# A change to a kernel

A Trainium2 kernel in raw Bass. Each change is traced through the code before it is run; then its result is given, and at the end why.

## The inputs

From the reference program:

~~~python
D_MODEL = 1024
BATCH = 1
SEQ = 512
DEPTH = 1
DEC_BATCH = 1
DEC_SEQ = 64
PAST_LEN = 256
CHUNK = 64
Q_BLOCK = 128
N_MEM = 256
FOX_HEADS = 8
FOX_HEAD_DIM = 64
FOX_WIDTH = FOX_HEADS * FOX_HEAD_DIM
MLA_HEADS = 8
MLA_NOPE_DIM = 64
MLA_ROPE_DIM = 32
MLA_V_DIM = 64
MLA_WIDTH = MLA_HEADS * MLA_V_DIM
MLA_Q_RANK = 384
MLA_KV_RANK = 256
MIX_WIDTH = FOX_WIDTH + MLA_WIDTH
MEM_HEADS = 4
MEM_HEAD_DIM = 128
MEM_WIDTH = MEM_HEADS * MEM_HEAD_DIM
D_FF = -(-8 * D_MODEL // (3 * 256)) * 256
ROPE_THETA = 10000.0
RMS_EPS = 1e-6
FORGET_BIAS_INIT = 3.0
FOX_SCALE = FOX_HEAD_DIM ** -0.5
MLA_SCALE = (MLA_NOPE_DIM + MLA_ROPE_DIM) ** -0.5
MEM_SCALE = MEM_HEAD_DIM ** -0.5
IN_SPLITS = (FOX_WIDTH, FOX_WIDTH, FOX_WIDTH, FOX_HEADS, MLA_Q_RANK, MLA_KV_RANK, MLA_ROPE_DIM)
IN_WIDTH = 3 * FOX_WIDTH + FOX_HEADS + MLA_Q_RANK + MLA_KV_RANK + MLA_ROPE_DIM
kernel_name = "hybrid_fox_mla_streaming_step"
~~~

The reference program's inputs, by name, type and shape:

~~~text
x_prompt: float32 [1, 512, 1024]
x_sample: float32 [1, 64, 1024]
mem_prompt: float32 [1, 256, 1024]
cache_fox_k: float32 [1, 1, 256, 8, 64]
cache_fox_v: float32 [1, 1, 256, 8, 64]
cache_fox_logf: float32 [1, 1, 256, 8]
cache_mla_ckv: float32 [1, 1, 256, 256]
cache_mla_kr: float32 [1, 1, 256, 32]
cache_mem_k: float32 [1, 1, 256, 4, 128]
cache_mem_v: float32 [1, 1, 256, 4, 128]
g_mix: float32 [1, 1024]
w_in: float32 [1, 1024, 2216]
b_f: float32 [1, 8]
g_cq: float32 [1, 384]
w_uq: float32 [1, 384, 768]
g_ckv: float32 [1, 256]
w_ukv: float32 [1, 256, 1024]
g_fox_out: float32 [1, 512]
g_mla_out: float32 [1, 512]
w_o: float32 [1, 1024, 1024]
g_mem_src: float32 [1, 1024]
w_mk: float32 [1, 1024, 512]
w_mv: float32 [1, 1024, 512]
g_mem: float32 [1, 1024]
w_mq: float32 [1, 1024, 512]
w_mo: float32 [1, 512, 1024]
g_ffn: float32 [1, 1024]
w_gate: float32 [1, 1024, 2816]
w_up: float32 [1, 1024, 2816]
w_down: float32 [1, 2816, 1024]
g_final: float32 [1024]
~~~

## The kernel

This version passes the check below. Parts that the changes do not touch are left out, as marked.

~~~python
from contextlib import ExitStack
import numpy as np
import concourse.bass as bass
from concourse import mybir
F32 = mybir.dt.float32
F32R = mybir.dt.float32r
BF16 = mybir.dt.bfloat16
ALU = mybir.AluOpType
ACT = mybir.ActivationFunctionType
AX = mybir.AxisListType.X
D = 1024
TP, TS = 512, 64
T = TP + TS
HT = T // 2
PAST = 256
NK = TP + PAST + TS
H, HD = 8, 64
QR, KVR, RD = 384, 256, 32
NM, MH, MD = 256, 4, 128
# ... lines 20 to 27 left out
MLA_SCALE = (HD + RD) ** -0.5
# ... lines 29 to 32 left out
IN_W = 3 * H * HD + H + QR + KVR + RD
# ... lines 34 to 39 left out
B_UQ = B_TAIL + 8
B_UKV = B_UQ + 4
B_WO = B_UKV + 2
B_MKV = B_WO + 8
# ... lines 44 to 51 left out
C_COS = C_ROPE + T
# ... lines 53 to 56 left out
def build(nc, i_, o_, cum_dram):
    end = nc.sbuf_usable_end
    cursor = (nc.sbuf_base + 63) // 64 * 64
    def place(name, shape, dt, at):
        size = int(np.prod(shape[1:])) * (2 if dt == BF16 else 4)
        assert at + size <= end, (name, at, size, end)
        return nc.alloc_sbuf_tensor_at(name, list(shape), dt, offset=at), at + (size + 63) // 64 * 64
    xT, cursor = place("xT", [128, KT, T], F32, cursor)
# ... lines 65 to 68 left out
    rstd, cursor = place("rstd", [128, T], F32, cursor)
# ... lines 70 to 72 left out
    sqacc, cursor = place("sqacc", [128, T], F32, cursor)
    ones, cursor = place("ones", [128, 128], F32, cursor)
    tmp2, cursor = place("tmp2", [128, 2, T], F32, cursor)
    hbase = cursor
    hhi, cursor = place("hhi", [128, KT, T], F32R, hbase)
    hlo, cursor = place("hlo", [128, KT, T], F32R, cursor)
    vbase = cursor
    hidhi, c = place("hidhi", [128, FT, T], F32R, vbase)
    hidlo, c = place("hidlo", [128, FT, T], F32R, c)
    yg, c = place("yg", [128, KT, T], F32, hbase)
    yout, c = place("yout", [128, 2, D], F32, c)
    qraw, c = place("qraw", [128, 4, T], F32, vbase)
    kraw, c = place("kraw", [128, 4, NK], F32, c)
# ... lines 86 to 92 left out
    cqT, c = place("cqT", [128, 3, T], F32, bslot)
    ckvT, c = place("ckvT", [128, 2, NK], F32, c)
# ... lines 95 to 97 left out
    ncum, _ = place("ncum", [8, NK], F32, c)
    probs, c = place("probs", [128, 5, 512], F32, c)
    krT, c = place("krT", [128, NK], F32, c)
    oT, cend = place("oT", [128, 8, T], F32, c)
# ... lines 102 to 107 left out
    ckr, c2 = place("ckr", [128, 2, RD], F32, c2)
    ropt, c2 = place("ropt", [128, 160], F32, c2)
    assert c2 <= cend
    maskb, c = place("maskb", [128, 2, 128], BF16, cend)
    identb, c = place("identb", [128, 128], BF16, c)
    rope, c = place("rope", [128, T], F32, c)
# ... lines 114 to 125 stand in the diff
    vm, c = place("vm", [128, 7, H * HD], F32, c)
# ... lines 127 to 135 stand in the diff
    qmh, c1 = place("qmh", [128, 2, T], F32R, vbase)
    qml, c1 = place("qml", [128, 2, T], F32R, c1)
    kmh, c1 = place("kmh", [128, 2, 512], F32R, c1)
    kml, c1 = place("kml", [128, 2, 512], F32R, c1)
    vmh, c1 = place("vmh", [128, 2, 4, 128], F32R, c1)
    vml, c1 = place("vml", [128, 2, 4, 128], F32R, c1)
# ... lines 142 to 145 left out
    mqT, c = place("mqT", [128, MH, T], F32, c)
# ... lines 147 to 149 left out
    assert c <= end
    mohi, c = place("mohi", [128, MH, T], F32R, hbase)
    molo, c = place("molo", [128, MH, T], F32R, c)
    with ExitStack() as ctx:
# ... lines 154 to 160 left out
        def two(pair):
            return ps[:, 2 * pair:2 * pair + 2, 0:HT]
# ... lines 163 to 168 left out
        w_used = sem("w_used")
# ... lines 170 to 172 left out
        s_sq, s_acc, s_ms = sem("s_sq"), sem("s_acc"), sem("s_ms")
        s_std, s_rstd = sem("s_std"), sem("s_rstd")
        s_ev = sem("s_ev")
# ... lines 176 to 181 left out
        s_tc, s_tcev = sem("s_tc"), sem("s_tcev")
        s_krl = sem("s_krl")
        s_zero, s_vz, s_out = sem("s_zero"), sem("s_vz"), sem("s_out")
        s_chi, s_clo = sem("s_chi"), sem("s_clo")
        s_qcp, s_qr = sem("s_qcp"), sem("s_qr")
        s_vmev, s_qrope = sem("s_vmev"), sem("s_qrope")
        s_krp = sem("s_krp")
# ... lines 189 to 195 left out
        def dmas(b):
            return 7 if B_UQ <= b < B_UKV else 4 if B_UKV <= b < B_WO else 1
        def loaded(b):
            return 16 * sum(dmas(x) for x in range(b % RAWS, b + 1, RAWS))
        NORMS = dict(mix=8, fox=4, mla=4, mem=8, ffn=8, fin=8)
        sq0, acc0, nth = {}, {}, {}
        for k, name in enumerate(NORMS):
            before = list(NORMS.values())[:k]
            nth[name], sq0[name], acc0[name] = k, sum(before), sum(before) + k
        E_QK, E_UQ, E_UKV, E_WO, E_MQ, E_MO, E_DOWN = 0, 8, 16, 20, 28, 32, 40
# ... lines 206 to 210 left out
        class Attn:
            def __init__(self, name, heads):
                self.name, self.heads = name, heads
                self.mem = name == "mem"
                self.prep_a, self.prep_p = sem(f"{name}_prep_a"), sem(f"{name}_prep_p")
                self.prep_va, self.prep_vp = sem(f"{name}_prep_va"), sem(f"{name}_prep_vp")
                self.pv0 = sem(f"{name}_pv0")
                self.qk = sem(f"{name}_qk")
# ... lines 219 to 222 left out
                self.pv, self.oc, self.o = sem(f"{name}_pv"), sem(f"{name}_oc"), sem(f"{name}_o")
                if name == "fox":
# ... lines 225 to 227 left out
                if self.mem:
                    self.pthi_t, self.ptlo_t, self.q, self.k, self.v = mpth, mptl, mqT, mkT, memv
                self.p = mprobs if self.mem else probs
                self.sfree = self.mx if name == "fox" else self.ex
            def cols(self, u):
                if self.mem:
# ... lines 234 to 242 left out
            def blocks(self, u):
                return 2 if self.mem else (u + 1 if u < 4 else 3)
# ... lines 245 to 247 left out
            def kept(self, t, u):
                n = self.blocks(u)
                if self.mem:
# ... lines 251 to 257 left out
        FOX, MLA, MEM = Attn("fox", H), Attn("mla", H), Attn("mem", MH)
        def need(eng, s, value, i=0, per=0):
            if isinstance(i, int):
                if value + per * i > 0:
                    eng.wait_ge(s, value + per * i)
            else:
                eng.wait_ge(s, i * per + value)
        small_loads = [
# ... lines 266 to 273 left out
            (rope[:, :], i_["consts"][:, C_ROPE:C_ROPE + T]),
# ... lines 275 to 290 left out
        def _(pe):
# ... lines 292 to 296 left out
            def a_block(b, kn, k0, xh, xl, pair, first, last, wait_k=None, weights=None):
                for k in range(kn):
                    if wait_k is not None:
                        pe.wait_ge(s_hlo, wait_k + k + 1)
                    for half in range(2):
                        cols = slice(half * HT, half * HT + HT)
                        w = (weights or (lambda lo, k: wv(b, lo, kn, 128)[:, k, :]))
                        mm = product(ps[:, 2 * pair + half, 0:HT], b, ((w(0, k), w(1, k)),
                                     (xh[:, k0 + k, cols], xl[:, k0 + k, cols])),
                                     first and k == 0, last and k == kn - 1)
                return mm
            def mean_square(name):
                pe.wait_ge(s_acc, acc0[name] + 1 + NORMS[name])
                for half in range(2):
                    mm = nc.tensor.matmul(ps[:, 6 + half, 0:HT], ones[:, :], sqacc[:, half * HT:half * HT + HT],
                                          start=True, stop=True)
                mm.then_inc(s_ms, 1)
# ... lines 314 to 322 left out
            def qk_body(i, first):
                for c in range(4):
                    b = B_QK + c
                    need(pe, w_lo, b + 1, i, 4)
                    need(pe, s_ev, E_QK + c - 1, i, 4)
                    a_block(b, KT, 0, hhi, hlo, c % 2, True, True,
                            N_MIX if first and c == 0 else None).then_inc(w_used, 1)
            pe.wait_ge(s_x, KT)
            mean_square("mix")
# ... lines 332 to 334 left out
            pe.wait_ge(s_rstd, nth["mix"] + 1)
# ... lines 336 to 339 left out
            def b_block(b, kn, k0, width, banks, xh, xl, cols, first, last):
                for k in range(kn):
                    for tt, bank in enumerate(banks):
                        a, n = cols(tt)
                        mm = product(ps[0:n, bank, 0:width], b,
                                     ((xh[:, k0 + k, a:a + n], xl[:, k0 + k, a:a + n]),
                                      (wv(b, 0, kn, width)[:, k, :], wv(b, 1, kn, width)[:, k, :])),
                                     first and k == 0, last and k == kn - 1)
                return mm
            tokens = lambda tt: (128 * tt, tok(tt))
            pe.wait_ge(s_ev, E_QK + 8)
            for c in range(4):
                pe.wait_ge(w_lo, B_V + c + 1)
                b_block(B_V + c, 2, 2 * c, 512, range(TT), hhi, hlo, tokens, c == 0, c == 3).then_inc(w_used, 1)
# ... lines 354 to 360 left out
            for g in range(2):
                pe.wait_ge(s_vev, TT) if g == 0 else pe.wait_ge(s_tail, TT)
                for c in range(4):
                    b = B_TAIL + 4 * g + c
                    pe.wait_ge(w_lo, b + 1)
                    b_block(b, 2, 2 * c, TG, range(TT), hhi, hlo, tokens, c == 0, c == 3).then_inc(w_used, 1)
# ... lines 367 to 385 left out
            for j in range(3):
                at = 1024 * ((j + 1) % 2)
                if j >= 1:
                    pe.wait_ge(s_tcev, j)
# ... lines 390 to 394 left out
            for j in range(3):
                at = 1024 * (j % 2)
                pe.wait_ge(s_tcev, 3 + j)
                c0, w = (H + QR + 128 * j, 128) if j < 2 else (H + QR + KVR, RD)
# ... lines 399 to 403 left out
                nc.tensor.transpose(flat[0:w, at + TP + PAST:at + NK], nat[0:TS, 4, c0:c0 + w],
                                    ident[0:TS, 0:TS]).then_inc(s_tc, 1)
            def attention(A):
                h_all = A.heads
                def scores(i, s):
                    u, c = s % 5, s // 5
                    if u == 0:
                        need(pe, A.prep_a, c + 1, i, 2)
# ... lines 412 to 414 left out
                    q = slice(128 * u, 128 * u + nq)
                    if A.mem:
                        ks = slice(0, 256) if u < 4 else slice(256, 512)
                        qt, kt = (qmh[:, c, q], qml[:, c, q]), (kmh[:, c, ks], kml[:, c, ks])
                        product(out, None, (qt, kt), True, True).then_inc(A.qk, 1)
                        return
                    ks = slice(0, A.cols(u)) if u < 4 else slice(TP, NK)
                    qt, kt = (qh[:, c, q], ql[:, c, q]), (kh[:, c, ks], kl[:, c, ks])
                    masked = A.name == "fox" or u < 4
                    mm = product(out, None, (qt, kt), True, not masked)
                    if masked:
                        n = nq
                        m = maskb[:, 0 if A.name == "fox" else 1, 0:n]
                        mm = nc.tensor.matmul(out[:, A.cols(u) - n:A.cols(u)], identb[:, 0:n], m, start=False, stop=True)
                    mm.then_inc(A.qk, 1)
                def turn(i, s):
# ... lines 431 to 433 left out
                    n = A.rows(u) if A.mem else 128
# ... lines 435 to 438 left out
                def values(i, c):
                    need(pe, A.ptlo, 5 * c + 5, i, 10)
                    need(pe, A.prep_va, c + 1, i, 2)
# ... lines 442 to 444 left out
                    for kb in range(2 if A.mem else 4):
                        for lo in range(2):
                            t = A.ptlo_t if lo else A.pthi_t
                            if A.mem:
                                rhs, out = t[:, 512 * kb:512 * kb + 512], ps[:, 5, 0:512]
                                mm = nc.tensor.matmul(out, vmh[:, hc, kb, :], rhs, start=(kb == 0 and lo == 0), stop=(kb == 1 and lo == 1))
                                if lo == 0:
                                    nc.tensor.matmul(out, vml[:, hc, kb, :], rhs, start=False, stop=False)
                            else:
                                rhs, out = t[:, 512 * kb:512 * kb + 512 - 128 * kb], ps[:, 5, 128 * kb:512]
                                mm = nc.tensor.matmul(out, vh[:, hc, kb, :], rhs, start=(kb == 0 and lo == 0), stop=(kb == 3 and lo == 1))
                        if kb == (1 if A.mem else 0):
                            mm.then_inc(A.pv0, 1)
                    n = 2 if A.mem else 3
                    at = 1024 if A.mem else 13 * 128
                    for kb in range(n):
                        for lo in range(2):
                            t = A.ptlo_t if lo else A.pthi_t
                            rhs, out = t[:, at + TS * kb:at + TS * kb + TS], ps[:, 6, 0:TS]
                            v = vmh[:, hc, 2 + kb, :] if A.mem else vh[:, hc, 4 + kb, :]
                            mm = nc.tensor.matmul(out, v, rhs, start=(kb == 0 and lo == 0), stop=(kb == n - 1 and lo == 1))
                            if A.mem and lo == 0:
                                nc.tensor.matmul(out, vml[:, hc, 2 + kb, :], rhs, start=False, stop=False)
                    mm.then_inc(A.pv, 1)
                def pair(i, first):
                    for s in range(10):
                        scores(i, s)
                        if not (first and s < 3):
                            turn(i, s - 3)
                        if s % 5 == 4 and not (first and s == 4):
                            values(i, s // 5 - 1)
                pair(0, True)
                if h_all // 2 > 2:
                    with pe.Fori(1, h_all // 2 - 1) as i:
                        pair(i, False)
                pair(h_all // 2 - 1, False)
                turn(h_all // 2, -3)
                turn(h_all // 2, -2)
                turn(h_all // 2, -1)
# ... lines 484 to 490 stand in the diff
                for c in range(2):
                    n = uq_n + c
                    if n >= 2:
                        pe.wait_ge(s_ev, E_UQ + n - 1)
                    if n == 0:
                        pe.wait_ge(s_clo, 5)
                    mm = a_block(B_UQ + j, 3, 0, cqhi, cqlo, n % 2, True, True,
                                 weights=lambda lo, k: wv(B_UQ + j, lo, 3, 256)[:, k, 128 * c:128 * c + 128])
                    if c == 0:
# ... lines 500 to 505 stand in the diff
                for q in range(2):
                    n = 2 * g + q
                    pe.wait_ge(s_ev, E_UKV + n - 1)
                    for half in range(2):
                        cols = slice(416 * half, 416 * half + 416)
                        for k in range(2):
                            w = [wv(b, lo, 2, 512)[:, k, 128 * q:128 * q + 128] for lo in range(2)]
                            mm = product(ps[:, 2 * (n % 2) + half, 0:416], b, (w, (ckvhi[:, k, cols], ckvlo[:, k, cols])),
                                         k == 0, k == 1)
                    mm.then_inc(s_qr, 1)
                for t in range(7):
                    m = 7 * g + t
# ... lines 518 to 523 stand in the diff
                                     ((ckvhi[:, k, 128 * t:128 * t + rows], ckvlo[:, k, 128 * t:128 * t + rows]), w),
                                     k == 0, k == 1)
                    mm.then_inc(w_used if t == 6 else s_mt, 1)
            pe.wait_ge(s_ev, E_UKV + 4)
            pe.wait_ge(s_vmev, 14)
            attention(MLA)
            mean_square("mla")
            def a_loop(base, e0, n0, xh, xl, kn, iters):
                def body(i, first):
                    for c in range(4):
                        need(pe, w_lo, base + c + 1, i, 4)
                        need(pe, s_ev, e0 + c - 1, i, 4)
                        a_block(base + c, kn, 0, xh, xl, c % 2, True, True,
                                n0 if first and c == 0 else None).then_inc(w_used, 1)
# ... lines 538 to 541 left out
            a_loop(B_WO, E_WO, N_OUT, hhi, hlo, KT, 2)
            for kt in range(KT):
                if kt == 0:
                    pe.wait_ge(s_memin, 16 * 3)
                    pe.wait_ge(s_ev, E_WO + 8)
# ... lines 547 to 551 left out
            mean_square("mem")
            for w in range(2):
                for c in range(4):
# ... lines 555 to 558 left out
                    elif c == 0:
                        pe.wait_ge(s_std, nth["mem"] + 1)
                    b_block(b, 2, 2 * c, 512, (4 + 2 * w, 5 + 2 * w), memT_h, memT_l, tokens, c == 0, c == 3)\
                        .then_inc(w_used, 1)
# ... lines 563 to 570 left out
            pe.wait_ge(s_ev, E_MQ + 4)
            attention(MEM)
            pe.wait_ge(MEM.o, MH)
            a_loop(B_MO, E_MO, None, mohi, molo, 4, 2)
            pe.wait_ge(s_ev, E_MO + 8)
            mean_square("ffn")
            def ffn(i, first):
                for c in range(4):
# ... lines 579 to 581 left out
                    else:
                        need(pe, s_hf, c // 2 - 1, i, 2)
                        if first and c == 3:
                            pe.wait_ge(s_std, nth["ffn"] + 1)
                    a_block(B_FF + c, KT, 0, hhi, hlo, c, True, True,
                            N_FFN if first and c == 0 else None).then_inc(w_used, 1)
# ... lines 588 to 592 left out
            def down(i, c2):
                k0 = 0
                for c, kn in enumerate(DOWN_K):
                    need(pe, w_lo, B_DOWN + 4 * c2 + c + 1, i, 8)
                    if c == 0:
                        need(pe, s_ev, E_DOWN + c2 - 1, i, 2)
                    a_block(B_DOWN + c, kn, k0, hidhi, hidlo, c2, c == 0, c == 3).then_inc(w_used, 1)
# ... lines 600 to 603 left out
            mean_square("fin")
            for tt in range(TT):
                if tt >= 2:
                    pe.wait_ge(s_yev, tt - 1)
                elif tt == 0:
                    pe.wait_ge(s_yg, KT)
                    pe.wait_ge(s_ev, E_DOWN + 8)
# ... lines 611 to 615 left out
                if tt == 0:
                    pe.wait_ge(s_rstd, nth["fin"] + 1)
# ... lines 618 to 622 left out
        def _(act):
            copy = ACT.Copy
            def split(c, i=0, per=0):
                act.wait_ge(w_load[c % RAWS], loaded(c) + i * (16 * per // RAWS) if per else loaded(c))
                need(act, w_used, c - SLOTS + 1, i, per)
                nc.scalar.activation(whi[:, c % SLOTS, :], wraw[:, c % RAWS, :], copy).then_inc(w_hi, 1)
# ... lines 629 to 632 left out
            def square(name, j, src, i=0, per=0):
                need(act, s_acc, acc0[name] + j, i, per)
                nc.scalar.activation(tmp2[:, j % 2, :], src, ACT.Square).then_inc(s_sq, 1)
            def std(name, n):
                act.wait_ge(s_ms, nth[name] + 1)
                act.wait_ge(s_const, 1)
                nc.scalar.activation(halves(rstd[:, :]), two(3), ACT.Sqrt, bias=small[:, S_EPS:S_EPS + 1],
                                     scale=1.0 / n).then_inc(s_std, 1)
# ... lines 641 to 646 stand in the diff
            act.wait_ge(s_acc, 1)
            for j in range(KT):
                act.wait_ge(s_tx, j + 1)
                nc.scalar.activation(xT[:, j, :], flat[:, 1024 * (j % 2):1024 * (j % 2) + T], copy).then_inc(s_x, 1)
                act.wait_ge(s_x, j + 1)
# ... lines 652 to 655 left out
            std("mix", D)
# ... lines 657 to 659 left out
            for tt in range(TT):
# ... lines 661 to 664 left out
                nc.scalar.activation(kout[0:n, tt % 2, :], ps[0:n, 5 + tt % 2, :], copy).then_inc(s_kout, 1)
# ... lines 666 to 679 left out
            act.wait_ge(s_std, 1)
# ... lines 681 to 692 left out
            nc.scalar.activation(ncum[:, 0:TP], ps[0:8, 5, :], copy, scale=-1.0)
            nc.scalar.activation(ncum[:, TP:NK], ps[0:8, 6, 0:NK - TP], copy, scale=-1.0).then_inc(s_ncum, 1)
            act.wait_ge(s_ncum, 1)
            act.dma_start(cum_dram, ncum[:, :]).then_inc(s_cumd, 16)
            act.wait_ge(s_logf, 1)
            lf = ropt[:, 120:160].rearrange("p (t h) -> p t h", h=H)
            with nc.allow_non_contiguous_dma(reason="rows of 8"):
                store(o_["p_fox_logf"].rearrange("(t p) n -> p t n", p=128), lf[:, 0:4, :])
                store(o_["s_fox_logf"], lf[0:TS, 4, :])
# ... lines 702 to 707 stand in the diff
                nc.scalar.activation(cqT[:, j, :], flat[:, at:at + T], copy, scale=gains[:, G_CQ + j:G_CQ + j + 1])\
                    .then_inc(s_tcev, 1)
            for j in range(3):
                act.wait_ge(s_tc, 5 + j)
                at = 1024 * (j % 2)
                if j < 2:
                    nc.scalar.activation(ckvT[:, j, :], flat[:, at:at + NK], copy).then_inc(s_tcev, 1)
                else:
                    nc.scalar.activation(krT[0:RD, :], flat[0:RD, at:at + NK], copy)
                    nc.scalar.activation(krT[64:64 + RD, :], flat[0:RD, at:at + NK], copy).then_inc(s_tcev, 1)
            store(o_["p_mla_ckv"].rearrange("(t p) n -> p t n", p=128), nat[:, 0:4, H + QR:H + QR + KVR])
# ... lines 719 to 747 stand in the diff
                    need(act, A.mx, s + 1, i, 10)
                    if A.name != "fox":
                        need(act, A.tr, s - 4, i, 10)
                    src = A.p[0:n, u, 0:w] if A.name == "fox" else A.score(s)
                    nc.scalar.activation(A.p[0:n, u, 0:w], src, ACT.Exp, bias=small[0:n, S_NMAX + u:S_NMAX + u + 1],
                                         scale=-1.0 if A.name == "fox" else 1.0,
                                         accum_out=small[0:n, S_SUM + u:S_SUM + u + 1]).then_inc(A.ex, 1)
                def turned_hi(i, s):
# ... lines 756 to 759 left out
                    if u == 1:
                        need(act, A.pv, c, i, 2)
                    nc.scalar.activation(A.kept(A.pthi_t, u), A.turned(s), copy).then_inc(A.pthi, 1)
                def out(i, c):
                    need(act, A.pv, c + 1, i, 2)
                    if A.mem:
                        nc.scalar.activation(mohi[:, 2 * i + c, :], flat[:, 5 * 512:5 * 512 + T], copy).then_inc(A.oc, 1)
                        return
                    need(act, A.o, c, i, 2)
                    nc.scalar.activation(osum[:, :], flat[64:128, 5 * 512:5 * 512 + T], copy).then_inc(A.oc, 1)
                def pair(i, first, last):
                    for s in range(10):
                        if s % 5 == 4:
                            expo(i, s)
                        if not (first and s < 4):
                            turned_hi(i, s - 4)
# ... lines 776 to 789 stand in the diff
                        pair(i, False, False)
                pair(np_ - 1, False, True)
                turned_hi(np_, -4)
                out(np_, -2)
                for s in (-3, -2, -1):
                    turned_hi(np_, s)
# ... lines 796 to 819 stand in the diff
                    rows = 128 if t < 6 else TS
# ... lines 821 to 834 stand in the diff
                square("mla", j, oT[:, 4 + j, :])
            std("mla", 512)
            act.dma_start(memn[:, :, :], i_["mem_prompt"].rearrange("(t p) n -> p t n", p=128)).then_inc(s_memin, 16)
            act.dma_start(memk[:, 2:4, :], i_["cache_mem_k"].rearrange("(t p) n -> p t n", p=128)).then_inc(s_memin, 16)
            act.dma_start(memv[:, 2:4, :], i_["cache_mem_v"].rearrange("(t p) n -> p t n", p=128)).then_inc(s_memin, 16)
            act.wait_ge(w_used, B_UKV + 2)
            for j in range(KT):
                act.wait_ge(s_onorm, j + 1)
                nc.scalar.activation(hhi[:, j, :], oT[:, j, :], copy).then_inc(s_hhi, 1)
            def update(name, base, iters, squares=True):
                act.wait_ge(s_acc, acc0[name] + 1)
                with act.Fori(0, iters) as i:
                    for c in range(4):
                        need(act, s_ev, {"mem": E_WO, "ffn": E_MO}[name] + c + 1, i, 4)
                        need(act, s_acc, acc0[name] + c, i, 4)
# ... lines 850 to 852 left out
            act.wait_ge(s_acc, acc0["mla"] + 5)
# ... lines 854 to 860 left out
            update("mem", B_WO, 2)
            act.wait_ge(s_kt, TT + KT)
            for kt in range(KT):
# ... lines 864 to 866 left out
                nc.scalar.activation(memT_h[:, kt, :], flat[:, at:at + NM], copy, scale=gains[:, G_SRC + kt:G_SRC + kt + 1])\
                    .then_inc(s_mth, 1)
            std("mem", D)
            act.wait_ge(w_used, B_WO + 8)
# ... lines 871 to 876 left out
            for m in range(MH):
                act.wait_ge(s_mkt, m + 1)
                nc.scalar.activation(mkT[:, m, :], ps[:, m, :], copy).then_inc(s_mktev, 1)
            for c in range(4):
                split(B_MQ + 4 + c)
            act.wait_ge(s_ev, E_MQ + 4)
            act.wait_ge(s_mktev, MH)
            attention(MEM)
# ... lines 885 to 887 left out
            std("ffn", D)
            act.wait_ge(s_out, 16 * N_OUT_ALL)
            assert outs[0] == N_OUT_ALL
            with act.Fori(0, FT // 2) as i:
                for f in range(2):
# ... lines 893 to 896 left out
                    nc.scalar.activation(hidhi[:, 2 * i + f, :], tmp2[:, 1, :], copy).then_inc(s_hidhi, 1)
                    split(B_FF + 5 + 2 * f, i, 4)
            act.wait_ge(s_acc, acc0["fin"] + 1)
            act.wait_ge(w_used, B_DOWN)
            def final_tile(i):
                nc.scalar.activation(yg[:, i, :], xT[:, i, :], copy, scale=gains[:, bass.ds(i + G_FIN, 1)])\
                    .then_inc(s_yg, 1)
            with act.Fori(0, 7) as i:
                for c in range(4):
                    split(B_DOWN + 4 + c, i, 4)
                need(act, s_ev, E_DOWN + 1, i, 1)
                need(act, s_acc, acc0["fin"] + 1, i, 1)
                nc.scalar.activation(tmp2[:, 0, :], xT[:, i, :], ACT.Square).then_inc(s_sq, 1)
                final_tile(i)
            act.wait_ge(s_ev, E_DOWN + 8)
            act.wait_ge(s_acc, acc0["fin"] + 8)
            nc.scalar.activation(tmp2[:, 0, :], xT[:, 7, :], ACT.Square).then_inc(s_sq, 1)
            final_tile(7)
            std("fin", D)
            act.wait_ge(s_rcol, 2)
            for tt in range(TT):
# ... lines 918 to 921 left out
                nc.scalar.activation(yout[0:n, tt % 2, :], flat[0:n, 1024 * (tt % 2):1024 * (tt % 2) + D], copy,
# ... lines 923 to 925 left out
        def _(dve):
# ... lines 927 to 929 left out
            def start_norm(name):
                need(dve, s_ms, nth[name])
                v.memset(sqacc[:, :], 0.0).then_inc(s_acc, 1)
            def accumulate(name, j, i=0, per=0, slot=None):
                need(dve, s_sq, sq0[name] + j + 1, i, per)
                need(dve, s_acc, acc0[name] + 1 + j, i, per)
                v.tensor_tensor(sqacc[:, :], sqacc[:, :], tmp2[:, j % 2 if slot is None else slot, :], ALU.add)\
                    .then_inc(s_acc, 1)
            def reciprocal_std(name):
                dve.wait_ge(s_std, nth[name] + 1)
                v.reciprocal(rstd[:, :], rstd[:, :]).then_inc(s_rstd, 1)
                dve.wait_ge(s_rstd, nth[name] + 1)
# ... lines 942 to 949 left out
            for j in range(KT):
                operand_lo(j, N_MIX, G_MIX)
                accumulate("mix", j)
            reciprocal_std("mix")
            for j in range(8):
                dve.wait_ge(w_used, B_QK + j + 1)
                if j < 4:
                    v.scalar_tensor_tensor(halves(qraw[:, j, :]), two(j % 2), FOX_SCALE, halves(rstd[:, :]),
                                           ALU.mult, ALU.mult).then_inc(s_ev, 1)
                else:
                    b, rest = 2 * (j % 2), TP - HT
                    v.tensor_tensor(kraw[:, j - 4, 0:HT], ps[:, b, 0:HT], rstd[:, 0:HT], ALU.mult)
                    v.tensor_tensor(kraw[:, j - 4, HT:TP], ps[:, b + 1, 0:rest], rstd[:, HT:TP], ALU.mult)
                    v.tensor_tensor(kraw[:, j - 4, TP + PAST:NK], ps[:, b + 1, rest:HT], rstd[:, TP:T], ALU.mult)\
                        .then_inc(s_ev, 1)
# ... lines 965 to 972 left out
            v.memset(vraw[64:128, 6, :], 0.0).then_inc(s_vz, 1)
            dve.wait_ge(w_used, B_V + 4)
# ... lines 975 to 977 left out
            for g in range(2):
                dve.wait_ge(w_used, B_TAIL + 4 * g + 4)
# ... lines 980 to 1019 left out
            v.memset(probs[0:TS, 4, 320:384], 0.0).then_inc(s_vz, 1)
            def attention(A):
                def maxima(i, s):
                    u, c = s % 5, s // 5
                    n, w = A.rows(u), A.cols(u)
                    need(dve, A.qk, s + 1, i, 10)
                    nmax = small[0:n, S_NMAX + u:S_NMAX + u + 1]
                    if A.name == "fox":
# ... lines 1028 to 1033 left out
                        v.tensor_tensor_reduce(A.p[0:n, u, 0:w], A.score(s), nck[0:n, c, at:at + w], -1.0, BIG,
# ... lines 1035 to 1052 left out
                def out(i, c):
                    need(dve, A.oc, c + 1, i, 2)
                    o = flat[:, 5 * 512:5 * 512 + T]
                    if A.mem:
# ... lines 1057 to 1059 left out
                    v.tensor_tensor(oT[64 * p:64 * p + 64, A.o0 + (i - 1 if c < 0 else i), :], o[0:64], osum[:, :], ALU.add)\
                        .then_inc(A.o, 1)
                def pair(i, first):
                    for s in range(10):
                        if not (first and s < 5):
                            turned_lo(i, s - 5)
# ... lines 1066 to 1072 stand in the diff
                if np_ > 2:
                    with dve.Fori(1, np_ - 1) as i:
                        pair(i, False)
                pair(np_ - 1, False)
                normalise(np_, -1)
                out(np_, -2)
# ... lines 1079 to 1082 left out
            def group_norm(name, o0):
                start_norm(name)
                for j in range(4):
                    accumulate(name, j)
                reciprocal_std(name)
                for j in range(4):
                    v.scalar_tensor_tensor(oT[:, o0 + j, :], oT[:, o0 + j, :], gains[:, G_OUT + o0 + j:G_OUT + o0 + j + 1],
                                           rstd[:, :], ALU.mult, ALU.mult).then_inc(s_onorm, 1)
# ... lines 1091 to 1104 stand in the diff
                a, b = slice(r0, r0 + 32), slice(r0 + 32, r0 + 64)
                pr = two(n % 2)
                v.tensor_tensor(halves(tmp2[a, 1, :]), pr[b], halves(rope[b, :]), ALU.mult)
                v.tensor_tensor(halves(qm[a, n, :]), pr[a], halves(rope[a, :]), ALU.mult).then_inc(s_ev, 1)
                dve.wait_ge(s_ev, E_UQ + n + 1)
                v.tensor_tensor(qm[a, n, :], qm[a, n, :], tmp2[a, 1, :], ALU.add).then_inc(s_qrope, 1)
            v.memset(vm[64:128, 6, :], 0.0).then_inc(s_vz, 1)
            for n in range(4):
                dve.wait_ge(s_qr, 4 + n + 1)
                b = 2 * (n % 2)
                v.tensor_copy(km[:, n, :].rearrange("p (a b) -> p a b", a=2), ps[:, b:b + 2, 0:416]).then_inc(s_ev, 1)
            reciprocal_std("fox")
# ... lines 1117 to 1119 left out
            attention(MLA)
# ... lines 1121 to 1124 left out
            def update(name, base):
                start_norm(name)
                with dve.Fori(0, 2) as i:
                    for c in range(4):
                        need(dve, w_used, base + c + 1, i, 4)
                        x = xT[:, 4 * i + c, :]
                        v.tensor_tensor(halves(x), two(c % 2), halves(x), ALU.add).then_inc(s_ev, 1)
                        accumulate(name, c, i, 4)
            update("mem", B_WO)
# ... lines 1134 to 1142 left out
            reciprocal_std("mem")
            dve.wait_ge(s_mrstd, 1)
            for w, t_ in enumerate((memk, memv)):
                dve.wait_ge(w_used, B_MKV + 4 * w + 4)
                for t in range(2):
                    v.tensor_scalar(t_[:, t, :], ps[:, 4 + 2 * w + t, :], rcol[:, 5 + t:6 + t], None, ALU.mult).then_inc(s_mkv, 1)
            for j in range(4):
                dve.wait_ge(w_used, B_MQ + j + 1)
                v.scalar_tensor_tensor(halves(mqT[:, j, :]), two(j % 2), MEM_SCALE, halves(rstd[:, :]), ALU.mult, ALU.mult)\
                    .then_inc(s_ev, 1)
            attention(MEM)
# ... lines 1154 to 1158 left out
            with dve.Fori(0, FT // 2) as i:
                for t in range(2):
                    need(dve, w_used, B_FF + 2 * t + 1, i, 4)
                    v.tensor_tensor(halves(tmp2[:, 0, :]), two(2 * t), halves(rstd[:, :]), ALU.mult).then_inc(s_gr, 1)
                    need(dve, w_used, B_FF + 2 * t + 2, i, 4)
# ... lines 1164 to 1173 left out
            def last_update(i, c):
                need(dve, w_used, B_DOWN + 4 * c + 4, i, 8)
                x = xT[:, 2 * i + c, :]
                v.tensor_tensor(halves(x), two(c), halves(x), ALU.add).then_inc(s_ev, 1)
                accumulate("fin", c, i, 2, slot=0)
# ... lines 1179 to 1184 left out
        def _(pool):
            g = nc.gpsimd
            def rest(c, i=0, per=0):
                need(pool, w_hi, c + 1, i, per)
                g.tensor_tensor(wlo[:, c % SLOTS, :], wraw[:, c % RAWS, :], whi[:, c % SLOTS, :].bitcast(F32),
                                ALU.subtract).then_inc(w_lo, 1)
            def rests(first, count):
                with pool.Fori(0, count // 4) as i:
                    for c in range(4):
                        rest(first + c, i, 4)
            def preps(A):
                def prep(i, p):
                    r = slice(64 * p, 64 * p + 64)
                    head = 2 * i + p
                    if A.mem:
                        q, k = (qml[:, p, :], A.q[:, head, :], qmh[:, p, :]), (kml[:, p, :], A.k[:, head, :], kmh[:, p, :])
                        vl, vv, vhi = vml[:, p, :, :], A.v[:, :, bass.ts(head, 128)], vmh[:, p, :, :]
                    else:
                        rq = r if A.name == "fox" else slice(0, 128)
                        q = (ql[rq, p, :], A.q[rq, i if A.name == "fox" else head, :], qh[rq, p, :])
                        k = (kl[r, p, :], A.k[r, i, :], kh[r, p, :])
                        vl, vv, vhi = vh[:, p, :, 64:128], A.v[:, :, bass.ts(head, 64)], vh[:, p, :, 0:64]
                    need(pool, A.prep_vp, p, i, 2)
                    need(pool, A.prep_a, p + 1, i, 2)
                    g.tensor_tensor(q[0], q[1], q[2].bitcast(F32), ALU.subtract).then_inc(A.prep_p, 1)
                    need(pool, A.prep_p, 2 * p + 1, i, 4)
                    g.tensor_tensor(k[0], k[1], k[2].bitcast(F32), ALU.subtract).then_inc(A.prep_p, 1)
                    need(pool, A.prep_p, 2 * p + 2, i, 4)
                    need(pool, A.prep_va, p + 1, i, 2)
                    g.tensor_tensor(vl, vv, vhi.bitcast(F32), ALU.subtract).then_inc(A.prep_vp, 1)
                for p in range(2):
                    prep(0, p)
                with pool.Fori(1, A.heads // 2) as i:
                    for p in range(2):
                        prep(i, p)
            rests(0, B_UKV)
            pool.wait_ge(w_used, B_UQ)
# ... lines 1222 to 1230 stand in the diff
            g.tensor_tensor(kl[64:64 + RD, 0, :], krT[64:64 + RD, :], kh[64:64 + RD, 0, :].bitcast(F32), ALU.subtract)\
                .then_inc(s_krl, 1)
            pool.wait_ge(s_krl, 1)
            g.tensor_tensor(kl[0:RD, 1, :], krT[0:RD, :], kh[0:RD, 1, :].bitcast(F32), ALU.subtract)\
# ... lines 1235 to 1240 stand in the diff
        @block.sync
        def _(sp):
            def slot(c, k=None, n=None):
                r = wraw[:, c % RAWS, 0:k * n]
                return r.rearrange("p (k n) -> p k n", k=k)
            def load(c, src, i=0, per=0):
# ... lines 1247 to 1254 left out
            def columns(w, first, last, base):
                for i0 in ([0] if first == 0 else []):
                    for c in range(4):
                        load(base + c, w[:, 128 * c:128 * c + 128])
                with sp.Fori(max(first, 1), last) as i:
                    for c in range(4):
                        load(base + c, w[:, bass.ds(512 * i + 128 * c, 128)], i, 4)
# ... lines 1262 to 1278 left out
            sp.wait_ge(w_used, B_UQ)
            for c in range(2):
                sp.dma_start(nck[:, c, :], cum_dram[c:c + 1, :].to_broadcast([128, NK])).then_inc(s_nck[c], 16)
            with sp.Fori(1, H // 2) as i:
                for c in range(2):
                    need(sp, FOX.mx, 5 * c - 5, i, 10)
                    sp.dma_start(nck[:, c, :], cum_dram[bass.ds(2 * i + c, 1), :].to_broadcast([128, NK]))\
                        .then_inc(s_nck[c], 16)
            for g in range(2):
                b = B_UKV + g
# ... lines 1289 to 1294 left out
            columns(i_["w_o"], 0, 2, B_WO)
# ... lines 1296 to 1300 left out
            with sp.Fori(0, FT // 2) as i:
                for c in range(4):
                    load(B_FF + c, i_["w_up" if c % 2 else "w_gate"][:, bass.ds(256 * i + 128 * (c // 2), 128)], i, 4)
            with sp.Fori(0, KT) as i:
                k0 = 0
                for c, kn in enumerate(DOWN_K):
                    load(B_DOWN + c, i_["w_down"][128 * k0:128 * (k0 + kn), bass.ds(128 * i, 128)], i, 4)
# ... lines 1308 to 1315 left out
def constants():
# ... lines 1317 to 1323 left out
    half = RD // 2
# ... lines 1325 to 1329 left out
    for r0 in (0, 64):
        c[r0:r0 + 32, C_ROPE:C_ROPE + T] = np.concatenate([cos, cos], 1).T * sc
        c[r0 + 32:r0 + 64, C_ROPE:C_ROPE + T] = np.concatenate([-sin, sin], 1).T * sc
# ... lines 1333 to 1337 left out
def kernel(x_prompt, x_sample, mem_prompt, cache_fox_k, cache_fox_v, cache_fox_logf, cache_mla_ckv, cache_mla_kr,
# ... lines 1339 to 1354 left out
    outs = dict(y_prompt=(TP, D), y_sample=(TS, D), p_fox_k=(TP, 512), p_fox_v=(TP, 512), p_fox_logf=(TP, H),
                p_mla_ckv=(TP, KVR), p_mla_kr=(TP, RD), p_mem_k=(NM, 512), p_mem_v=(NM, 512), s_fox_k=(TS, 512),
                s_fox_v=(TS, 512), s_fox_logf=(TS, H), s_mla_ckv=(TS, KVR), s_mla_kr=(TS, RD))
# ... lines 1358 to 1360 left out
    cum = nc.dram_tensor("gate_sums", (H, NK), F32, kind="Internal").ap()
# ... lines 1362 to 1372 left out
~~~

## The check

Each version is built for the chip and then run in the instruction-level simulator with its race detector on. The run must end, and the outputs must be finite and agree with the reference within bounds. A version can fail by a data race, a semaphore race, a deadlock, NaN or inf, wrong values, a read of memory that it has not written, or a refusal by the build. The simulator fills memory that was never written with NaN and refuses most reads of bytes that still belong to an earlier tile. The race detector takes semaphore waits and drains, with what follows from them, as order. Queue order serves between TensorE's matmuls and transposes, except in the row-tile case below; on another engine it does not order a compute instruction's write after an earlier compute instruction's read, whatever the distance. It also counts as data races, when nothing orders them, two engines on one PSUM bank and 32-partition quadrant, reads included; two matmuls from different row tiles of one tiling mode into one bank and quadrant; and two Pool instructions in which different Q7 cores both read or both write the same 16 partitions, the cores being counted from each operand's start partition. A wait on an engine's compute instruction covers its earlier compute instructions. Most reads of SBUF or PSUM bytes last written under another tensor's name are refused, padding included.

## Change 1, to the kernel above

~~~diff
--- before.py
+++ after.py
@@ -114,12 +114,14 @@
     osum, c = place("osum", [64, T], F32, c)
     maskf, c = place("maskf", [128, 2, 128], F32, c)
     kout, _ = place("kout", [128, 2, H * HD], F32, bslot + 13696)
-    qh, c = place("qh", [128, 2, T], F32R, hbase)
+    kh, c = place("kh", [128, 2, NK], F32R, hbase)
+    kl, c = place("kl", [128, 2, NK], F32R, c)
+    ckv_base = hbase + 2 * 3 * T * 4
+    assert c <= ckv_base
+    vh, c = place("vh", [128, 2, 7, 128], F32R, ckv_base)
+    nck, c = place("nck", [128, 2, NK], F32, c)
+    qh, c = place("qh", [128, 2, T], F32R, c)
     ql, c = place("ql", [128, 2, T], F32R, c)
-    kh, c = place("kh", [128, 2, NK], F32R, c)
-    kl, c = place("kl", [128, 2, NK], F32R, c)
-    vh, c = place("vh", [128, 2, 7, 128], F32R, c)
-    nck, c = place("nck", [128, 2, NK], F32, c)
     assert c <= vbase
     qm, c = place("qm", [128, H, T], F32, vbase)
     km, c = place("km", [128, 4, NK], F32, c)
@@ -127,9 +129,10 @@
     assert c <= bslot
     cqhi, c = place("cqhi", [128, 3, T], F32R, hbase)
     cqlo, c = place("cqlo", [128, 3, T], F32R, c)
+    assert c == ckv_base
     ckvhi, c = place("ckvhi", [128, 2, NK], F32R, c)
     ckvlo, c = place("ckvlo", [128, 2, NK], F32R, c)
-    assert c <= vbase
+    assert c <= ckv_base + 2 * 7 * 128 * 4 + 2 * NK * 4
     memT_h, c = place("memT_h", [128, KT, NM], F32R, vbase)
     memT_l, c = place("memT_l", [128, KT, NM], F32R, c)
     memn, c = place("memn", [128, 2, D], F32, c)
@@ -484,7 +487,6 @@
                 values(h_all // 2, -1)
             pe.wait_ge(s_tcev, 7)
             attention(FOX)
-            mean_square("fox")
             for j in range(4):
                 pe.wait_ge(w_lo, B_UQ + j + 1)
                 uq_n = 2 * j
@@ -500,6 +502,7 @@
                         mm.then_inc(s_qr, 1)
                     else:
                         mm.then_inc(w_used, 1)
+            mean_square("fox")
             for g in range(2):
                 b = B_UKV + g
                 pe.wait_ge(w_lo, b + 1)
@@ -518,6 +521,8 @@
                     rows = 128 if t < 6 else TS
                     if m >= 4:
                         pe.wait_ge(s_vmev, m - 3)
+                    elif m == 2:
+                        pe.wait_ge(s_std, nth["fox"] + 1)
                     for k in range(2):
                         w = [wv(b, lo, 2, 512)[:, k, 256:512] for lo in range(2)]
                         mm = product(ps[0:rows, 4 + m % 4, 0:256], b,
@@ -641,6 +646,31 @@
             def operand(j, n0, src, gain):
                 nc.scalar.activation(hhi[:, j, :], src[:, j, :], copy, scale=gains[:, gain + j:gain + j + 1])\
                     .then_inc(s_hhi, 1)
+            def prep(A, i, c, parts="qk"):
+                p = c % 2
+                need(act, A.qk, 5 * c - 5, i, 10)
+                pair = i + c // 2
+                head = 2 * i + c
+                r = slice(64 * p, 64 * p + 64)
+                if "q" in parts:
+                    if A.mem:
+                        nc.scalar.activation(qmh[:, p, :], A.q[:, head, :], copy)
+                    elif A.name == "fox":
+                        nc.scalar.activation(qh[r, p, :], A.q[r, pair, :], copy)
+                    else:
+                        nc.scalar.activation(qh[:, p, :], A.q[:, head, :], copy)
+                if "k" in parts:
+                    if A.mem:
+                        nc.scalar.activation(kmh[:, p, :], A.k[:, head, :], copy).then_inc(A.prep_a, 1)
+                    else:
+                        nc.scalar.activation(kh[r, p, :], A.k[r, pair, :], copy).then_inc(A.prep_a, 1)
+            def prep_v(A, i, c):
+                p, head = c % 2, 2 * i + c
+                need(act, A.pv, c - 1, i, 2)
+                if A.mem:
+                    nc.scalar.activation(vmh[:, p, :, :], A.v[:, :, bass.ts(head, 128)], copy).then_inc(A.prep_va, 1)
+                else:
+                    nc.scalar.activation(vh[:, p, :, 0:64], A.v[:, :, bass.ts(head, 64)], copy).then_inc(A.prep_va, 1)
             for n, (dst, src) in enumerate(small_loads):
                 act.dma_start(dst, src).then_inc(s_in2, 16)
             act.wait_ge(s_in, 16 * N_IN)
@@ -702,6 +732,11 @@
             act.wait_ge(s_tc, 1)
             nc.scalar.activation(kraw[:, :, TP:TP + PAST], flat[:, 0:1024].rearrange("p (h n) -> p h n", h=4), copy)\
                 .then_inc(s_tcev, 1)
+            act.wait_ge(s_zero, 4)
+            act.wait_ge(s_vz, 1)
+            act.wait_ge(s_tcev, 1)
+            prep(FOX, 0, 0)
+            prep_v(FOX, 0, 0)
             for j in range(3):
                 act.wait_ge(s_tc, 2 + j)
                 at = 1024 * ((j + 1) % 2)
@@ -719,29 +754,7 @@
             store(o_["s_mla_ckv"], nat[0:TS, 4, H + QR:H + QR + KVR])
             store(o_["p_mla_kr"].rearrange("(t p) n -> p t n", p=128), nat[:, 0:4, H + QR + KVR:TAIL_W])
             store(o_["s_mla_kr"], nat[0:TS, 4, H + QR + KVR:TAIL_W])
-            def attention(A):
-                def prep(i, c):
-                    p = c % 2
-                    need(act, A.qk, 5 * c - 5, i, 10)
-                    pair = i + c // 2
-                    head = 2 * i + c
-                    r = slice(64 * p, 64 * p + 64)
-                    if A.mem:
-                        nc.scalar.activation(qmh[:, p, :], A.q[:, head, :], copy)
-                        nc.scalar.activation(kmh[:, p, :], A.k[:, head, :], copy).then_inc(A.prep_a, 1)
-                        return
-                    if A.name == "fox":
-                        nc.scalar.activation(qh[r, p, :], A.q[r, pair, :], copy)
-                    else:
-                        nc.scalar.activation(qh[:, p, :], A.q[:, head, :], copy)
-                    nc.scalar.activation(kh[r, p, :], A.k[r, pair, :], copy).then_inc(A.prep_a, 1)
-                def prep_v(i, c):
-                    p, head = c % 2, 2 * i + c
-                    need(act, A.pv, c - 1, i, 2)
-                    if A.mem:
-                        nc.scalar.activation(vmh[:, p, :, :], A.v[:, :, bass.ts(head, 128)], copy).then_inc(A.prep_va, 1)
-                    else:
-                        nc.scalar.activation(vh[:, p, :, 0:64], A.v[:, :, bass.ts(head, 64)], copy).then_inc(A.prep_va, 1)
+            def attention(A, prepared=False):
                 def expo(i, s):
                     u = s % 5
                     n, w = A.rows(u), A.cols(u)
@@ -776,14 +789,17 @@
                         if s % 5 < 4:
                             expo(i, s)
                         if s % 5 == 0 and not (last and s == 5):
-                            prep(i, s // 5 + 1)
-                        if s % 5 == 1 and not first:
+                            prep(A, i, s // 5 + 1, "q")
+                        if s % 5 == 1 and not (last and s == 6):
+                            prep(A, i, s // 5 + 1, "k")
+                        if s % 5 == 2 and not first:
                             out(i, s // 5 - 2)
-                        if s % 5 == 2 and not (first and s == 2):
-                            prep_v(i, s // 5)
+                        if s % 5 == 3 and not (first and s == 3):
+                            prep_v(A, i, s // 5)
                 np_ = A.heads // 2
-                prep(0, 0)
-                prep_v(0, 0)
+                if not prepared:
+                    prep(A, 0, 0)
+                    prep_v(A, 0, 0)
                 pair(0, True, False)
                 if np_ > 2:
                     with act.Fori(1, np_ - 1) as i:
@@ -796,24 +812,23 @@
                 out(np_, -1)
             act.wait_ge(s_out, 16 * N_OUT_NAT)
             assert outs[0] == N_OUT_NAT
-            act.wait_ge(s_zero, 4)
             act.wait_ge(s_vz, 2)
-            attention(FOX)
+            attention(FOX, prepared=True)
+            for j in range(3):
+                nc.scalar.activation(cqhi[:, j, :], cqT[:, j, :], copy).then_inc(s_chi, 1)
+            for j in range(2):
+                nc.scalar.activation(ckvhi[:, j, :], ckvT[:, j, :], copy).then_inc(s_chi, 1)
             act.wait_ge(s_acc, acc0["fox"] + 1)
             act.wait_ge(FOX.o, H)
             for j in range(4):
                 square("fox", j, oT[:, j, :])
-            std("fox", 512)
-            for j in range(3):
-                nc.scalar.activation(cqhi[:, j, :], cqT[:, j, :], copy).then_inc(s_chi, 1)
-            for j in range(2):
-                nc.scalar.activation(ckvhi[:, j, :], ckvT[:, j, :], copy).then_inc(s_chi, 1)
             for j in range(4):
                 for c in range(2):
                     n = 2 * j + c
                     act.wait_ge(s_qr, j + 1) if c == 0 else act.wait_ge(w_used, B_UQ + j + 1)
                     nc.scalar.activation(halves(qm[:, n, :]), two(n % 2), copy, scale=MLA_SCALE).then_inc(s_qcp, 1)
                 split(B_UQ + 4 + j)
+            std("fox", 512)
             for g in range(2):
                 for t in range(7):
                     act.wait_ge(s_mt, 6 * g + t + 1) if t < 6 else act.wait_ge(w_used, B_UKV + g + 1)
@@ -821,14 +836,19 @@
                     nc.scalar.activation(vm[0:rows, t, 256 * g:256 * g + 256], ps[0:rows, 4 + (7 * g + t) % 4, 0:256], copy)\
                         .then_inc(s_vmev, 1)
                 split(B_UKV + 4 + g)
-            act.wait_ge(s_zero, 6)
+                if g == 0:
+                    act.wait_ge(s_zero, 6)
+                    nc.scalar.activation(kh[64:64 + RD, 0, :], krT[64:64 + RD, :], copy)
+                    nc.scalar.activation(kh[0:RD, 1, :], krT[0:RD, :], copy).then_inc(s_krp, 1)
+                    act.wait_ge(s_qrope, 1)
+                    act.wait_ge(s_ev, E_UKV + 1)
+                    prep(MLA, 0, 0)
             act.wait_ge(s_vz, 3)
-            nc.scalar.activation(kh[64:64 + RD, 0, :], krT[64:64 + RD, :], copy)
-            nc.scalar.activation(kh[0:RD, 1, :], krT[0:RD, :], copy).then_inc(s_krp, 1)
             act.wait_ge(s_qrope, H)
             act.wait_ge(s_ev, E_UKV + 4)
             act.wait_ge(s_vmev, 14)
-            attention(MLA)
+            prep_v(MLA, 0, 0)
+            attention(MLA, prepared=True)
             act.wait_ge(s_acc, acc0["mla"] + 1)
             act.wait_ge(MLA.o, H)
             for j in range(4):
@@ -1066,7 +1086,7 @@
                         maxima(i, s)
                         if not (first and s < 1):
                             normalise(i, s - 1)
-                        if s % 5 == 1 and not first:
+                        if s % 5 == 2 and not first:
                             out(i, s // 5 - 2)
                 np_ = A.heads // 2
                 pair(0, True)
@@ -1091,14 +1111,15 @@
             dve.wait_ge(s_out, 16 * N_OUT_NAT)
             attention(FOX)
             start_norm("fox")
-            for j in range(4):
-                accumulate("fox", j)
             for j in range(3):
                 dve.wait_ge(s_chi, j + 1)
                 v.tensor_tensor(cqlo[:, j, :], cqT[:, j, :], f(cqhi[:, j, :]), ALU.subtract).then_inc(s_clo, 1)
             for j in range(2):
                 dve.wait_ge(s_chi, 3 + j + 1)
                 v.tensor_tensor(ckvlo[:, j, :], ckvT[:, j, :], f(ckvhi[:, j, :]), ALU.subtract).then_inc(s_clo, 1)
+            for j in range(4):
+                accumulate("fox", j)
+            dve.wait_ge(s_acc, acc0["fox"] + 5)
             for n in range(8):
                 dve.wait_ge(s_qcp, n + 1)
                 r0 = 64 if n % 2 == 0 else 0
@@ -1222,9 +1243,9 @@
             for t in (qh, ql, kh, kl):
                 g.memset(t[:, :, :].bitcast(F32), 0.0).then_inc(s_zero, 1)
             preps(FOX)
-            for b in range(B_UKV, B_WO + 4):
+            for b in range(B_UKV, B_WO + 2):
                 rest(b)
-            pool.wait_ge(w_used, B_WO)
+            pool.wait_ge(w_used, B_UKV)
             for t in (kh, kl):
                 g.memset(t[:, :, :].bitcast(F32), 0.0).then_inc(s_zero, 1)
             pool.wait_ge(s_krp, 1)
@@ -1235,6 +1256,8 @@
                 .then_inc(s_krl, 1)
             pool.wait_ge(s_krl, 2)
             preps(MLA)
+            rest(B_WO + 2)
+            rest(B_WO + 3)
             rests(B_WO + 4, B_MO + 4 - (B_WO + 4))
             preps(MEM)
             rests(B_MO + 4, B_END - (B_MO + 4))
~~~

### Trace

**Step 1. Hunks in order.**
- Layout: `kh`, `kl` go to `hbase`; `vh`, `nck` to `ckv_base`; `qh`, `ql` last. New asserts around `cqhi/cqlo/ckvhi/ckvlo`.
- PE: `mean_square("fox")` (banks 6, 7) moves behind the UQ blocks. UKV `m == 2` gains a wait on `s_std`.
- ACT: `prep`, `prep_v` are hoisted. FOX head 0 is prepared after the first `s_tcev`, behind `s_zero` 4 and `s_vz` 1.
- ACT pair loop: q part at `s%5==0`, k part at 1, `out` at 2, `prep_v` at 3.
- ACT after FOX: `cqhi`, `ckvhi` precede the squares; `std("fox")` follows the UQ copies; MLA head 0 is prepared inside `g == 0`.
- DVE: `out` at `s%5==2`; the `cqlo/ckvlo` block goes before `accumulate`; a wait on `acc0["fox"] + 5` is added.
- Pool: rests stop at `B_WO + 2`, memsets wait for `B_UKV`, and two rests follow `preps(MLA)`.

**Step 2. Bytes from hbase.** `kh` is 0–6656 and `kl` ends at 13312. `ckv_base` is 2·3·576·4 = 13824. `vh` adds 7168 (20992), `nck` 6656 (27648), `qh` 4608 (32256), `ql` 4608 (36864). `vbase` is 2·8·576·4 = 36864, so the assert holds exactly. `cqhi` and `cqlo` end at 13824, so the equality holds. `ckvhi` ends at 20480 and `ckvlo` at 27136, below 27648. All sizes are multiples of 64.

**Step 3. Can the early `s_zero` wait deadlock?** Pool reaches its memsets after `rests(0, B_UKV)` and `w_used >= B_UQ`. The rests need ACT splits up to `B_UKV - 1`. From line 702 to the old `s_zero` wait the printed ACT code holds no split, so those splits already lie ahead of the new wait. PE increments `w_used` to `B_UQ` in the tail blocks, ahead of the transposes. `s_vz` 1 is the early `vraw` memset. No cycle.

**Step 4. Are the sources of early FOX prep complete?** `s_zero` 4 implies `w_used` `B_UQ`, hence PE passed `s_ev` 8 (`qraw`, `kraw`) and `s_vev` TT (`vraw`). The past columns of `kraw` are ACT's own, closed by `act.wait_ge(s_tcev, 1)`. The cached V load and its wait stand in lines left out; no printed line removes such a wait. The destinations lie in the old `hhi/hlo` bytes, whose PE readers ended by `w_used` `B_UQ`. The stores behind `s_out` that are printed come from `nat` and the `ropt` view, outside hbase.

**Step 5. Pair loop, reuse of slots.** Head c reuses side c%2 after `A.qk >= 5c-5`: s=0 gives 10i, s=5 gives 10i+5, and both halves make the same wait. Only the k part increments `prep_a`; it covers ACT's earlier q copy. The last trip skips q at s=5 and k at s=6 consistently. `prep_v` at s=3 waits `pv >= 2i-1`, at s=8 `pv >= 2i`. PE runs `values(i, -1)` at s=4, needing `prep_va >= 2i`, given in the previous trip at s=8; `values(i, 0)` at s=9 needs the one from s=3. The first trip has `prep_v` 0 beforehand.

**Step 6. Can the later `out` deadlock?** In a middle trip, ACT at s=2 needs `pv >= 2i-1`, which PE produced at s=9 of trip i-1. At s=7 it needs 2i, from PE s=4. That `values` needs `turned_lo(-1)`, which DVE issues at s=4, and `turned_hi(-1)`, which ACT issues at s=3. DVE `out` at s=2 waits for ACT `out` at s=2, which follows only `expo(2)`; DVE issued `maxima(2)` before its own `out`. PE lines 442–444 are unseen, but the head 2i-2 result is released before PE s=4 needs it. It moves forward.

**Step 7. `cqhi`, `ckvhi` before `FOX.o`.** `cqhi/cqlo` cover `kh/kl`. ACT's final turned copies depend on PE turns issued after the last scores. `ckvhi` covers `vh`; `out(np_, -1)` waited for the final `pv`. `ckvlo` covers the end of `vh` and `nck`; DVE's earlier `nck` reads need more than queue order, and the chain maxima → `A.mx` → ACT → `s_chi` → DVE supplies it. `cqT` and `ckvT` are closed by PE's `s_tcev` 7.

**Step 8. tmp2 and the norm.** Accumulations still precede the RoPE write to `tmp2[a, 1, :]`, now without the `cqlo/ckvlo` block between them. DVE reads slot 1 in accumulate 3, so a write after a read arises. `dve.wait_ge(s_acc, acc0["fox"] + 5)` counts the memset and four adds, closing it. ACT supplies all `s_chi` before the squares, so no cycle.

**Step 9. PSUM.** UQ uses banks 0–3 behind `s_clo` 5, which follows both engines' last attention reads. `mean_square` then writes 6 and 7 while ACT and DVE may still read 0–3. The Trainium skill's PSUM page makes a shared bank and quadrant on two engines a collision, so `m = 2` (bank 6) matters: it waits for `s_std`, and `m = 3` follows. `m = 0, 1` use 4, 5. ACT `std` waits for `s_ms` and precedes the t copies, while PE `mean_square` needs only DVE adds already issued before the UQ evictions. No cycle.

**Step 10. Early MLA zeroing.** `w_used >= B_UKV` ends all UQ reads of `cqhi/cqlo`. The memsets touch 0–13312; `ckvhi` starts at 13824. `s_zero` reaches 6, then ACT copies `krT`. The Pool rests before that stop at `B_WO + 1`, whose splits (`B_UQ + 4 + j`, j=3) ACT issued earlier. With the old bound Pool would have waited for the g=1 split; the new bound removes that.

**Step 11. Early MLA head 0.** `s_qrope` 1 completes `qm[:, 0]`; `s_ev` 17 is the `km[:, 0]` copy. It writes `qh` (27648 up, beyond `ckvlo`'s 27136) and `kh[0:64, 0]`, disjoint from rows 64–95 that Pool may be reading. Pool's `ql`, `kl` writes avoid ckv bytes too. `vh` does overlap ckv; `prep_v` comes after ACT has waited `w_used >= B_UKV + 2`, `s_vz` 3 and `s_vmev` 14, and Pool waits `prep_va`. Rows 96–127 of `kh` side 0 are zeroed under the name `kh`; `qh`, `ql` are rewritten in full, so they need no memset.

**Step 12. Delayed rests.** `B_WO + 2, 3` are first used after MLA attention. ACT's splits of them need raw slots freed by earlier rests; for two or more raw slots, `B_WO + 1` suffices. RAWS is unseen, but `c % RAWS` with lookahead loads implies several. The `w_lo` order stays ascending.

**Step 13. Weighing.** No fault was followed to failure. The riskiest access is the early `prep(MLA, 0, 0)` and Pool's follow-up beside live ckv operands, closed by the byte split at 13824/27136 and by `prep_v` being held back. What remains is unseen load waits and raw slot counts. The forecast is a pass.

Verdict before the run: it passes the check (chance of passing: 85 in 100).

### Result

The version passed the check.

## Why change 1 passed

A near version failed with a data race:

~~~text
RaceCondition: Single-core race (core 0)
WRITE(tmp2_60) without proper synchronization with prior op READ(tmp2_60) which is DVE instruction #318, but this WRITE is only synchronized with DVE instructions through #317.
Prior Instruction I-6230 : DVE TensorTensor wait:S[s_acc]>=13 out=[dt.float32@sqacc_58_set:[[576, 128], [1, 576]]] in=[dt.float32@sqacc_58_set:[[576, 128], [1, 576]], dt.float32@tmp2_60_set+576:[[1152, 128], [1, 576]]] op=AluOpType.add  update:S[s_acc]++1
[cut]
~~~

From that version to this one:

~~~diff
--- before.py
+++ after.py
@@ -1120,4 +1120,5 @@
             for j in range(4):
                 accumulate("fox", j)
+            dve.wait_ge(s_acc, acc0["fox"] + 5)
             for n in range(8):
                 dve.wait_ge(s_qcp, n + 1)
~~~

The easiest place to break is DVE's own reuse of `tmp2`. `acc0["fox"]` is 8 + 1 = 9. `accumulate("fox", 3)` waits `s_acc` 13 and reads `tmp2` slot 1; it then raises `s_acc` to 14. The next DVE block writes `halves(tmp2[a, 1, :])`. The check does not let queue order on DVE put a write after an earlier read.

In the kernel before the change, DVE's `s_chi` waits stood after the adds. ACT issued those copies after `std("fox", 512)`, which waits for `s_ms`. PE raised that only after `s_acc` 14. That chain covered the last add.

The change issues the `s_chi` copies before the squares and puts `mean_square("fox")` behind the UQ blocks. The `s_qcp` waits now prove that the squares are done, and through the last square's wait on `s_acc` 12 only the first two adds, not the last one. `dve.wait_ge(s_acc, acc0["fox"] + 5)` waits for 14: one memset and four adds.

The near version lacks only that line. Its message names the add waiting `S[s_acc]>=13` and reading `tmp2_60_set+576` as DVE #318, with order known only through #317. The 13 covers the add before it, and nothing covers #318. The writing instruction is cut; it is likely the first `tmp2[a, 1, :]` product. The deciding rule comes from the check, and the message confirms it.

The trace in hindsight. The forecast was right. Step 8 decided it: it found the write after the read of slot 1 and closed it with the `acc0["fox"] + 5` wait, counted as "the memset and four adds", which is 9 + 5 = 14. One detail of step 6 is false: in ACT's trip at s=2, `out` follows `turned_hi(i, -2)` as well as `expo(2)`; PE issues the turn for -2 at s=1, so its conclusion stands. Step 12 rested on a guess about `RAWS`, and steps 4 and 6 on lines left out. The pass settles, for the simulator, the doubts about unseen load waits and raw slots; the chip was not run.

To carry over. When copies and a PE step are moved across a DVE accumulation, check whether a later DVE write to the scratch buffer was ordered after the last add only through the moved chain, and whether a wait on the last add's own increment replaces it.
